# A change to a kernel

A Trainium2 kernel in Tile. Each change is traced through the code before it is run; then its result is given, and at the end why.

## The inputs

From the reference program:

~~~python
D_MODEL = 2048
BATCH = 1
SEQ = 256
DEPTH = 1
HEAD_DIM = 128
N_HEADS_A = 8
N_HEADS_B = 8
MIX_WIDTH = (N_HEADS_A + N_HEADS_B) * HEAD_DIM
KV_RANK = 256
IDX_HEADS = 16
IDX_DIM = 64
TOPK_MAX = 256
N_BUCKETS = 32
MAX_DISTANCE = 128
D_FF = 5632
CONV_WIDTH = 3
Q_BLOCK = 128
EPS = 1e-6
COL_SIZES = (
    N_HEADS_A * HEAD_DIM,
    KV_RANK,
    IDX_HEADS * IDX_DIM,
    IDX_DIM,
    IDX_HEADS,
    N_HEADS_B * HEAD_DIM,
    N_HEADS_B * HEAD_DIM,
    N_HEADS_B * HEAD_DIM,
    N_HEADS_B,
)
D_IN = sum(COL_SIZES)
kernel_name = 'hymba_dsa_fox_convffn_layer'
_drawn_inputs = setup_inputs
def setup_inputs(seed: int = 0) -> dict:
    key = jax.random.key(seed)
    ks = jax.random.split(key, 15)
    f32 = jnp.float32
    n = lambda k, s: jax.random.normal(k, s, f32)
    return {
        'x': n(ks[0], (BATCH, SEQ, D_MODEL)),
        'w_in': n(ks[1], (DEPTH, D_MODEL, D_IN)) * D_MODEL ** -0.5,
        'kv_norm_g': 1.0 + 0.02 * n(ks[2], (DEPTH, KV_RANK)),
        'w_uk': n(ks[3], (DEPTH, N_HEADS_A, HEAD_DIM, KV_RANK)) * KV_RANK ** -0.5,
        'w_uv': n(ks[4], (DEPTH, N_HEADS_A, KV_RANK, HEAD_DIM)) * KV_RANK ** -0.5,
        't5_table': 0.5 * n(ks[5], (N_BUCKETS, N_HEADS_A)),
        'fgate_b': 3.0 + 0.1 * n(ks[6], (DEPTH, N_HEADS_B)),
        'w_o': n(ks[7], (DEPTH, MIX_WIDTH, D_MODEL)) * MIX_WIDTH ** -0.5,
        'norm1_g': 1.0 + 0.02 * n(ks[8], (DEPTH, D_MODEL)),
        'norm2_g': 1.0 + 0.02 * n(ks[9], (DEPTH, D_MODEL)),
        'w_up': n(ks[10], (DEPTH, D_MODEL, 2 * D_FF)) * D_MODEL ** -0.5,
        'conv_w': 0.5 * n(ks[11], (DEPTH, CONV_WIDTH, 2 * D_FF)),
        'conv_b': 0.02 * n(ks[12], (DEPTH, 2 * D_FF)),
        'w_down': n(ks[13], (DEPTH, D_FF, D_MODEL)) * D_FF ** -0.5,
        'final_g': 1.0 + 0.02 * n(ks[14], (D_MODEL,)),
    }
def setup_inputs(seed=0):
    import zlib
    import numpy as np
    out = dict(_drawn_inputs(seed))
    spreads = {}
    factors = {'kv_norm_g': 8.0, 'fgate_b': 35.696, 'norm2_g': 4.828, 'conv_b': 4.455, 'final_g': 7.749}
    for name, (base, spread) in spreads.items():
        noise = np.random.default_rng([zlib.crc32(name.encode()), seed]).standard_normal(out[name].shape)
        drawn = base * np.exp(spread * noise) if base else spread * noise
        out[name] = __import__('jax').numpy.asarray(drawn.astype(out[name].dtype))
    for name, factor in factors.items():
        out[name] = (out[name] * factor).astype(out[name].dtype)
    return out
~~~

## The kernel

This version passes the check below.

~~~python
import math
from contextlib import ExitStack
import numpy as np
import concourse.bass as bass
import concourse.tile as tile
from concourse import mybir
from concourse._compat import with_exitstack
from concourse.masks import make_identity
F32 = mybir.dt.float32
F32R = mybir.dt.float32r
AF = mybir.ActivationFunctionType
ALU = mybir.AluOpType
T = 256
DM = 2048
KT = DM // 128
FF = 5632
FT = FF // 128
EPS = 1e-6
BIG = 1e30
HEADS = 8
NB, MAXD = 32, 128
G1, G2, GF, KVG, FB, CW, CB = 0, 16, 32, 48, 50, 51, 51 + 264
NVEC = CB + 88
NG = CW
RAW, WB, LOOK = 3, 4, 2
MANUAL = ("PE", "Activation", "DVE", "Pool")
@with_exitstack
def layer(ctx: ExitStack, tc: tile.TileContext, xT: bass.AP, vec: bass.AP, onehot: bass.AP,
          table: bass.AP, win: bass.AP, wkv: bass.AP, wo: bass.AP, wup: bass.AP, wdn: bass.AP,
          out: bass.AP):
    nc = tc.nc
    pe, act, dve, pool = nc.tensor, nc.scalar, nc.vector, nc.gpsimd
    PSUM = bass.MemoryType.PSUM
    const = ctx.enter_context(tc.tile_pool(name="const", bufs=1))
    wpool = ctx.enter_context(tc.tile_pool(name="weights", bufs=1))
    tmp = ctx.enter_context(tc.tile_pool(name="tmp", bufs=2))
    psa = ctx.enter_context(tc.tile_pool(name="psa", bufs=3, space=PSUM))
    psb = ctx.enter_context(tc.tile_pool(name="psb", bufs=5, space=PSUM))
    dram = ctx.enter_context(tc.tile_pool(name="dram", bufs=1, space=bass.MemoryType.DRAM))
    ctx.enter_context(tc.manual_schedule(engines={getattr(mybir.EngineType, e) for e in MANUAL}))
    def f32(ap):
        return ap.bitcast(F32)
    clock = [0.0]
    queue = []
    def step(job):
        try:
            job[0] = max(clock[0], job[0]) + next(job[1])
        except StopIteration:
            queue.remove(job)
    def due():
        return min(queue, key=lambda j: j[0])
    def tick(ns):
        clock[0] += ns
        while queue and due()[0] <= clock[0]:
            step(due())
    def later(gen, lag=0):
        job = [clock[0] + lag, gen]
        queue.append(job)
        return job
    def finish(*jobs):
        while any(j in queue for j in jobs):
            step(due())
    def wait(*jobs):
        while any(j in queue for j in jobs):
            yield 200
    vt = const.tile([128, NVEC], F32, name="vt")
    x_sb = const.tile([128, KT, T], F32, name="x_sb")
    xg = const.tile([128, KT, 2, T], F32R, name="xg")
    ident = const.tile([128, 128], F32, name="ident")
    ones = const.tile([128, 2], F32, name="ones")
    mhalf = const.tile([128, 2], F32, name="mhalf")
    dve.memset(ones, 1.0)
    act.activation(mhalf, ones, AF.Copy, scale=-0.5)
    def split(h, l, src, scale=None, n=T):
        if scale is None:
            act.activation(h, src, AF.Copy)
            yield 250 + n * 0.85
            dve.tensor_sub(l, src, f32(h))
        else:
            act.activation(h, src, AF.Copy, scale=scale)
            yield 250 + n * 0.85
            dve.scalar_tensor_tensor(l, src, scale, f32(h), op0=ALU.mult, op1=ALU.subtract)
        yield 200 + n * 1.1
    class Stream:
        def __init__(self):
            self.loads, self.pieces, self.split, self.loaded, self.taken = [], [], 0, 0, 0
            self.ready, self.jobs = [], []
        def add(self, src, n, before=None, cuts=None):
            for o in range(0, n, 1024):
                self.pieces.append((len(self.loads), o, min(1024, n - o), before))
            self.loads.append((src, n, cuts))
        def load(self, upto):
            while self.loaded <= min(upto, len(self.loads) - 1):
                src, n, cuts = self.loads[self.loaded]
                raw = wpool.tile([128, 2048], F32, name="raw", bufs=RAW)
                self.loads[self.loaded] = raw
                cuts = cuts or [(0, n, None)]
                for o, e, other in cuts:
                    if other:
                        other()
                    nc.sync.dma_start(raw[:, o:e], src[:, o:e])
                self.loaded += 1
        def prepare(self, upto):
            yield from wait(*self.jobs[:-1])
            while self.split <= min(upto, len(self.pieces) - 1):
                e, o, n, before = self.pieces[self.split]
                if o == 0:
                    self.load(e + RAW - 1)
                wh = wpool.tile([128, 1024], F32R, name="wh", bufs=WB)
                wl = wpool.tile([128, 1024], F32R, name="wl", bufs=WB)
                if before:
                    yield from before(o // 1024)
                raw = self.loads[e]
                for c in range(0, n, 512 if self.split < 2 else 1024):
                    m = min(512 if self.split < 2 else 1024, n - c)
                    yield from split(wh[:, c:c + m], wl[:, c:c + m], raw[:, o + c:o + c + m], n=m)
                self.ready.append((wh, wl))
                self.split += 1
        def take(self):
            self.jobs = self.jobs[-1:]
            self.jobs.append(later(self.prepare(self.taken + LOOK)))
            while len(self.ready) <= self.taken:
                step(due())
            self.taken += 1
            return self.ready[self.taken - 1]
    ws = Stream()
    def mac(acc, wh, wl, r, first, last):
        pe.matmul(acc, wh, r, start=first, stop=False, skip_group_check=True)
        pe.matmul(acc[:, 0], wl, r[:, 0], start=False, stop=last, skip_group_check=True)
    def evict(acc, out=None):
        t = tmp.tile([128, T], F32, name="ev_t")
        act.activation(t, acc[:, 1], AF.Copy)
        yield 550
        u = tmp.tile([128, T], F32, name="ev_u", bufs=3) if out is None else out
        dve.tensor_add(u, acc[:, 0], t)
        yield 500
        return u
    def proj(n, rhs):
        acc = psa.tile([128, 2, T], F32, name="acc")
        for k in range(n):
            if k % 8 == 0:
                wh, wl = ws.take()
            c = slice(k % 8 * 128, k % 8 * 128 + 128)
            mac(acc, wh[:, c], wl[:, c], rhs(k), k == 0, k == n - 1)
            tick(325)
        return acc
    def xrhs(k):
        return xg[:, k]
    def token_scale(sqsums, width):
        ps = psb.tile([128, 512], F32, name="att")
        for tt in range(2):
            for n, q in enumerate(sqsums):
                pe.matmul(ps[:, tt:tt + 1], q[:, tt * 128:tt * 128 + 128], ones[:, 0:1],
                          start=(n == 0), stop=(n == len(sqsums) - 1))
        yield 700
        v = tmp.tile([128, 2], F32, name="ts_v")
        dve.tensor_scalar(v, ps[:, 0:2], 1.0 / width, EPS, op0=ALU.mult, op1=ALU.add)
        yield 200
        r = tmp.tile([128, 2], F32, name="ts_r")
        e = tmp.tile([128, 2], F32, name="ts_e")
        pool.tensor_tensor(r, v, mhalf, op=ALU.pow)
        yield 850
        r2 = tmp.tile([128, 2], F32, name="ts_r2")
        dve.tensor_mul(e, r, r)
        dve.scalar_tensor_tensor(e, v, -0.5, e, op0=ALU.mult, op1=ALU.mult)
        dve.scalar_tensor_tensor(r2, e, 1.5, r, op0=ALU.add, op1=ALU.mult)
        yield 800
        return r2
    def along_free(r):
        ps = psb.tile([128, 512], F32, name="att")
        for tt in range(2):
            pe.matmul(ps[:, tt * 128:tt * 128 + 128], r[:, tt:tt + 1].to_broadcast([128, 128]), ident,
                      start=True, stop=True)
        yield 900
        return ps[:, :T]
    with ExitStack() as mctx:
        mixp = mctx.enter_context(tc.tile_pool(name="mixp", bufs=1))
        mix = mixp.tile([128, 16, 2, T], F32R, name="mix")
        with ExitStack() as actx:
            ap1 = actx.enter_context(tc.tile_pool(name="ap1", bufs=1))
            ap2 = actx.enter_context(tc.tile_pool(name="ap2", bufs=2))
            sq = ap1.tile([128, T], F32, name="sqsum")
            rs1 = ap1.tile([128, 2], F32, name="rs1")
            rb = ap1.tile([128, T], F32, name="rb")
            rbq = ap1.tile([128, T], F32, name="rbq")
            def squares(c):
                s4 = ap1.tile([128, 4, T], F32, name="s4", tag="e0")
                act.activation(s4, x_sb[:, 4 * c:4 * c + 4], AF.Square)
                yield 1200
                p4 = sq if c == 0 else tmp.tile([128, T], F32, name="p4", bufs=1)
                dve.tensor_reduce(p4, s4.rearrange("p k t -> p t k"), axis=mybir.AxisListType.X, op=ALU.add)
                yield 1300
                if c:
                    pool.tensor_add(sq, sq, p4)
                    yield 900
            def norm1():
                yield from wait(*sqjobs)
                r = yield from token_scale([sq], DM)
                dve.tensor_copy(rs1, r)
                ps = yield from along_free(r)
                act.activation(rb, ps, AF.Copy)
                act.activation(rbq, ps, AF.Copy, scale=128.0 ** -0.5)
                yield 900
            sqjobs = []
            def split_x(c):
                def before(n):
                    for k in (4 * c + 2 * n, 4 * c + 2 * n + 1):
                        yield from split(xg[:, k, 0], xg[:, k, 1], x_sb[:, k], vt[:, G1 + k:G1 + k + 1])
                    if n == 1:
                        sqjobs.append(later(squares(c), 800))
                return before
            def load_x(a, b):
                def go():
                    nc.sync.dma_start(x_sb[:, a:b], xT[:, a:b])
                    if a == 0:
                        nc.scalar.dma_start(vt[:, :NG], vec[:, :NG])
                return go
            ws.add(win[0], 2048, split_x(0), [(0, 512, load_x(0, 2)), (512, 1024, None), (1024, 2048, load_x(2, 4))])
            for c in range(1, 4):
                ws.add(win[c], 2048, split_x(c), [(0, 2048, load_x(4 * c, 4 * c + 4))])
            for n in range(4, 35):
                ws.add(win[n], 2048)
            ws.add(wkv[0], 1024)
            for pr in range(4):
                ws.add(win[35 + 2 * pr], 2048)
                if pr < 3:
                    ws.add(wkv[pr + 1], 1024)
                ws.add(win[36 + 2 * pr], 2048)
            for n in range(16):
                ws.add(wo[n], 2048)
            for n in range(88):
                ws.add(wup[n], 2048)
            for n in range(16):
                for c in (0, 2048, 4096):
                    m = min(2048, FF - c)
                    ws.add(wdn[n][:, c:c + m], m)
            ws.load(1)
            nc.scalar.dma_start(vt[:, NG:], vec[:, NG:])
            make_identity(nc, ident)
            accs = [psa.tile([128, 2, T], F32, name="acc") for _ in range(3)]
            accs.append(psb.tile([128, 2, T], F32, name="att"))
            s = ap1.tile([128, T], F32, name="s")
            kx = ap1.tile([128, 2, 2, T], F32R, name="kx")
            sm = ap1.tile([128, T], F32, name="sm")
            tm = ap1.tile([128, 2, 128], F32, name="tm")
            tn = ap1.tile([128, 2, 8], F32, name="tn")
            nhl = ap1.tile([128, 2, T], F32R, name="nhl")
            pool.memset(f32(kx), 0.0)
            pool.memset(sm, 0.0)
            def per_token():
                ps = psb.tile([128, 512], F32, name="att")
                for tt in range(2):
                    pe.transpose(ps[:, tt * 128:tt * 128 + 128], sm[:, tt * 128:tt * 128 + 128], ident)
                yield 700
                return ps[:, :256].rearrange("p (a c) -> p a c", a=2)
            def index_keys(acc):
                u = yield from evict(acc)
                yield from wait(n1)
                dve.tensor_mul(s, u, rb)
                yield 500
                dve.scalar_tensor_tensor(sm[64:80], s[64:80], 1.0 / 32.0, rb[64:80], op0=ALU.mult, op1=ALU.mult)
                yield from split(kx[0:64, 0, 0], kx[0:64, 1, 0], s[0:64])
                nc.sync.dma_start(f32(kx)[64:128, :, 1], f32(kx)[0:64, :, 0])
                ps = yield from per_token()
                act.activation(tm, ps, AF.Copy)
                yield 600
            def gates():
                yield from wait(mj)
                G = slice(96, 104)
                gw = ap1.tile([128, 5, T], F32, name="gw", tag="e0")
                z, ab, y, y2, pl = (gw[G, n] for n in range(5))
                e = ab
                P1, P2 = 1000, 900
                pool.tensor_scalar(z, s[G], vt[G, FB:FB + 1], None, op0=ALU.add)
                yield P1
                pool.tensor_scalar(y, z, -1.0, None, op0=ALU.mult)
                yield P1
                dve.tensor_tensor(ab, z, y, op=ALU.min)
                yield P2
                act.activation(e, ab, AF.Exp)
                yield 600
                pool.tensor_scalar(y2, e, 2.0, None, op0=ALU.add)
                yield P1
                dve.reciprocal(y, y2)
                yield 2500
                pool.tensor_mul(y, y, e)
                yield P2
                pool.tensor_mul(y2, y, y)
                yield P2
                pool.tensor_scalar(pl, y2, 2.0 / 17, 2.0 / 15, op0=ALU.mult, op1=ALU.add)
                yield P1
                for n in (13, 11, 9, 7, 5, 3, 1):
                    pool.tensor_mul(pl, pl, y2)
                    yield P2
                    pool.tensor_scalar(pl, pl, 2.0 / n, None, op0=ALU.add)
                    yield P1
                pool.tensor_mul(pl, pl, y)
                yield P2
                pool.tensor_scalar(z, z, -1.0, 0.0, op0=ALU.mult, op1=ALU.max)
                yield P1
                pool.tensor_add(pl, pl, z)
                pool.memset(ab, 1.0)
                yield P1
                dve.tensor_tensor_scan(sm[G], ab, pl, 0.0, ALU.mult, ALU.add)
                yield 900
                yield from split(nhl[:, 0], nhl[:, 1], sm)
                ps = yield from per_token()
                act.activation(tn, ps[:, :, 96:104], AF.Copy)
                yield 600
            av = ap1.tile([128, 4, T], F32, name="av", tag="e1")
            csq = [av[:, 2 + rt] for rt in range(2)]
            cT = ap1.tile([128, 2, 2, T], F32R, name="cT")
            def latent_half(rt, acc):
                u = yield from evict(acc)
                yield from wait(n1)
                dve.tensor_mul(av[:, rt], u, rb)
                yield 500
                act.activation(csq[rt], av[:, rt], AF.Square)
                yield 550
            def latent():
                yield from wait(*lj)
                r = yield from token_scale(csq, 256)
                rc = yield from along_free(r)
                for rt in range(2):
                    dve.scalar_tensor_tensor(av[:, rt], av[:, rt], vt[:, KVG + rt:KVG + rt + 1], rc,
                                             op0=ALU.mult, op1=ALU.mult)
                    yield 500
                for rt in range(2):
                    yield from split(cT[:, rt, 0], cT[:, rt, 1], av[:, rt])
            tdd = dram.tile([HEADS, 128, 384], F32, name="tdd")
            def t5():
                oh = ap2.tile([NB, 384], F32, name="oh", tag="p")
                nc.sync.dma_start(oh, onehot)
                tb = ap2.tile([NB, HEADS], F32, name="tb", tag="st")
                nc.sync.dma_start(tb, table)
                yield 10000
                ps = psb.tile([128, 512], F32, name="att")
                pe.matmul(ps[:HEADS, :384], tb, oh, start=True, stop=True)
                yield 1000
                td = ap2.tile([HEADS, 384], F32, name="td", tag="p")
                act.activation(td, ps[:HEADS, :384], AF.Copy)
                yield 1000
                nc.sync.dma_start(tdd[0:HEADS], td[:, None, :].to_broadcast([HEADS, 128, 384]))
            sc = ap1.tile([128, 384], F32, name="sc")
            def causal(t, fill):
                v = t[:, 128:384].rearrange("p (b j) -> p b j", b=2)
                pool.affine_select(v, v, pattern=[[0, 2], [-1, 128]], compare_op=ALU.is_ge, fill=fill,
                                   base=0, channel_multiplier=1)
            def query(acc, scale, box):
                u = yield from evict(acc)
                if scale is not None:
                    pool.tensor_mul(u, u, scale)
                    yield 850
                q = ap2.tile([128, 2, T], F32R, name="qk", bufs=4)
                yield from split(q[:, 0], q[:, 1], u)
                box.append(q)
            def index_scores(i, acc):
                box = []
                yield from query(acc, None, box)
                qi = box[0]
                yield from wait(mj)
                if i:
                    yield from wait(ij[i - 1])
                for tt in (1, 0):
                    nk = 128 + 128 * tt
                    d = psb.tile([128, 512], F32, name="att")
                    dv = d[:, :2 * nk].rearrange("p (a k) -> p a k", a=2)
                    ts = slice(tt * 128, tt * 128 + 128)
                    pe.matmul(dv, qi[:, 0, ts], kx[:, 0, :, :nk], start=True, stop=False)
                    pe.matmul(dv, qi[:, 0, ts], kx[:, 1, :, :nk], start=False, stop=False)
                    pe.matmul(dv, qi[:, 1, ts], kx[:, 0, :, :nk], start=False, stop=True)
                    yield 300 + 2.7 * nk
                    rl = ap2.tile([128, 512], F32, name="rl", tag="kk", bufs=4)
                    act.activation(rl[:, :2 * nk], d[:, :2 * nk], AF.Relu)
                    yield 350 + 1.7 * nk
                    o = sc[:, 0:256] if tt else sc[:, 256:384]
                    for a in range(2):
                        w = tm[:, tt, 64 + 2 * i + a:65 + 2 * i + a]
                        r = rl[:, a * nk:a * nk + nk]
                        if i == 0 and a == 0:
                            dve.tensor_scalar(o, r, w, None, op0=ALU.mult)
                        else:
                            dve.scalar_tensor_tensor(o, r, w, o, op0=ALU.mult, op1=ALU.add)
            wk = ap1.tile([128, 384], F32, name="wk")
            m8 = ap1.tile([128, 16], F32, name="m8")
            mb = ap1.tile([128, 384], F32, name="mb")
            def topk():
                yield from wait(*ij)
                yield 800
                causal(sc, -3e38)
                yield 1000
                for r in range(8):
                    for tt in (1, 0):
                        c = slice(0, 256) if tt else slice(256, 384)
                        src = wk if r else sc
                        dve.max(m8[:, tt * 8:tt * 8 + 8], src[:, c])
                        dve.match_replace(wk[:, c], m8[:, tt * 8:tt * 8 + 8], src[:, c], -3e38)
                        yield 1500
                dve.tensor_tensor(mb, wk, sc, op=ALU.is_equal)
                dve.tensor_scalar(mb, mb, -BIG, None, op0=ALU.mult)
            pts = []
            def head(q, k, comb, v, col, slot):
                lg = psb.tile([128, 512], F32, name="att")
                for tt in range(2):
                    ts = slice(tt * 128, tt * 128 + 128)
                    o = lg[:, tt * T:tt * T + T]
                    pe.matmul(o, q[:, 0, ts], k[:, 0], start=True, stop=False)
                    pe.matmul(o, q[:, 0, ts], k[:, 1], start=False, stop=False)
                    pe.matmul(o, q[:, 1, ts], k[:, 0], start=False, stop=True)
                yield 900
                p = ap2.tile([128, 384], F32, name="p")
                st = ap2.tile([128, 8], F32, name="st")
                parts = ((0, 256, 256, 0), (1, 0, 128, 256))
                for i, o, n, w in parts:
                    dve.tensor_tensor_reduce(out=p[:, w:w + n], in0=lg[:, o:o + n], in1=comb[:, w:w + n],
                                             op0=ALU.add, op1=ALU.min, scale=-1.0, scalar=3e38,
                                             accum_out=st[:, i:i + 1])
                yield 500
                for i, o, n, w in parts:
                    act.activation(p[:, w:w + n], p[:, w:w + n], AF.Exp, bias=st[:, i:i + 1], scale=-1.0,
                                   accum_out=st[:, 2 + i:3 + i])
                yield 1150
                dve.reciprocal(st[:, 4:6], st[:, 2:4])
                dve.tensor_scalar(p[:, 0:256], p[:, 0:256], st[:, 4:5], None, op0=ALU.mult)
                dve.tensor_scalar(p[:, 256:384], p[:, 256:384], st[:, 5:6], None, op0=ALU.mult)
                yield 900
                tp = psb.tile([128, 512], F32, name="att")
                for dst, s_ in ((128, 128), (256, 256), (384, 0)):
                    pe.transpose(tp[:, dst:dst + 128], p[:, s_:s_ + 128], ident)
                yield 950
                ph, pl_ = pts[slot % 2]
                yield from split(ph[:, 128:], pl_[:, 128:], tp[:, 128:], n=384)
                o = psb.tile([128, 512], F32, name="att")
                n = 0
                for kt, w in ((0, 256), (1, 0)):
                    for a, b in ((0, ph), (0, pl_), (1, ph)):
                        pe.matmul(o[:, :T], v[:, a, kt, col:col + 128], b[:, w:w + 256],
                                  start=(n == 0), stop=(n == 5))
                        n += 1
                yield 900
                yield from split(mix[:, slot, 0], mix[:, slot, 1], o[:, :T])
            def keys_values(wh, wl, box):
                wh, wl = (w.rearrange("p (a m c) -> p a m c", a=2, m=2) for w in (wh, wl))
                os_ = []
                for hh in range(2):
                    c = slice(hh * 128, hh * 128 + 128)
                    o = psb.tile([128, 512], F32, name="att")
                    n = 0
                    for rt in range(2):
                        for w, b in ((wh, 0), (wh, 1), (wl, 0)):
                            pe.matmul(o[:, :T], w[:, 0, rt, c], cT[:, rt, b], start=(n == 0), stop=(n == 5))
                            n += 1
                    yield 900
                    t = ap2.tile([128, 2, T], F32R, name="kk", tag="kk", bufs=4)
                    box.append(t)
                    yield from split(t[:, 0], t[:, 1], o[:, :T])
                o = psb.tile([128, 512], F32, name="att")
                for tt in range(2):
                    ts = slice(tt * 128, tt * 128 + 128)
                    n = 0
                    for rt in range(2):
                        for w, b in ((wh, 0), (wh, 1), (wl, 0)):
                            pe.matmul(o[:, tt * T:tt * T + T], cT[:, rt, b, ts], w[:, 1, rt, :],
                                      start=(n == 0), stop=(n == 5))
                            n += 1
                yield 1600
                v = ap2.tile([128, 2, 2, 256], F32R, name="v")
                box.append(v)
                yield from split(v[:, 0], v[:, 1], o.rearrange("p (a c) -> p a c", a=2), n=512)
            later(t5(), 6000)
            for c in range(4):
                if c < 3:
                    for n in range(2):
                        wh, wl = ws.take()
                        for j in range(2):
                            for f in range(4):
                                w = slice((4 * j + f) * 128, (4 * j + f) * 128 + 128)
                                k = 4 * c + 2 * n + j
                                mac(accs[f], wh[:, w], wl[:, w], xg[:, k], k == 0, False)
                                tick(325)
                else:
                    p = [ws.take(), ws.take()]
                    n1 = later(norm1())
                    for f in range(4):
                        for j in range(4):
                            wh, wl = p[j // 2]
                            w = slice((j % 2 * 4 + f) * 128, (j % 2 * 4 + f) * 128 + 128)
                            mac(accs[f], wh[:, w], wl[:, w], xg[:, 12 + j], False, j == 3)
                            tick(325)
                        if f == 0:
                            mj = later(index_keys(accs[0]))
                            later(gates(), 1000)
                        elif f == 3:
                            ij = [later(index_scores(0, accs[3]))]
                        else:
                            lj = (lj if f == 2 else []) + [later(latent_half(f - 1, accs[f]))]
            lat = later(latent(), 1000)
            identr = ap1.tile([128, 128], F32R, name="identr")
            act.activation(identr, ident, AF.Copy)
            for i in range(1, 8):
                ij.append(later(index_scores(i, proj(KT, xrhs))))
            tk = later(topk())
            def values(accs, v):
                for tt in range(2):
                    yield from split(v[:, 0, tt], v[:, 1, tt], accs[tt][:, 0], rs1[:, tt:tt + 1])
            def decay(cb, h):
                nk = psb.tile([128, 512], F32, name="att")
                sel = identr[:, 96 + h:97 + h].to_broadcast([128, 128])
                pe.matmul(nk[:, :T], sel, nhl[:, 0], start=True, stop=False)
                pe.matmul(nk[:, :T], sel, nhl[:, 1], start=False, stop=True)
                yield 500
                for tt, w, n in ((1, 0, 256), (0, 256, 128)):
                    dve.tensor_scalar(cb[:, w:w + n], nk[:, :n], tn[:, tt, h:h + 1], None, op0=ALU.subtract)
                yield 800
                causal(cb, -BIG)
            def head_b(acc, qbox, qjob, cb, djob, v, vjob, col, slot):
                box = []
                yield from query(acc, rb, box)
                yield from wait(qjob, djob, vjob)
                yield from head(qbox[0], box[0], cb, v, col, slot)
            for pr in range(4):
                accs = [psa.tile([128, 2, T], F32, name="acc") for _ in range(2)]
                for k in range(KT):
                    if k % 4 == 0:
                        wh, wl = ws.take()
                    c = slice(k % 4 * 256, k % 4 * 256 + 256)
                    for tt in range(2):
                        ts = slice(tt * 128, tt * 128 + 128)
                        a = accs[tt][:, 0]
                        pe.matmul(a, xg[:, k, 0, ts], wh[:, c], start=(k == 0), stop=False)
                        pe.matmul(a, xg[:, k, 0, ts], wl[:, c], start=False, stop=False)
                        pe.matmul(a, xg[:, k, 1, ts], wh[:, c], start=False, stop=(k == KT - 1))
                        tick(327)
                v = ap2.tile([128, 2, 2, 256], F32R, name="v")
                vjob = later(values(accs, v))
                if pr == 0:
                    for n in range(2):
                        hl = ap1.tile([128, 2, 512], F32R, name=f"pt{n}", tag=f"e{n}")
                        pool.memset(f32(hl)[:, :, :128], 0.0)
                        pts.append((hl[:, 0], hl[:, 1]))
                for hh in range(2):
                    h = 2 * pr + hh
                    cb = ap2.tile([128, 384], F32, name="comb")
                    djob = later(decay(cb, h), 1000)
                    acc = proj(KT, xrhs)
                    qbox = []
                    qjob = later(query(acc, rbq, qbox))
                    acc = proj(KT, xrhs)
                    later(head_b(acc, qbox, qjob, cb, djob, v, vjob, hh * 128, h))
            def bias(cb, h):
                for w, n, j in ((0, 256, 0), (256, 128, 128)):
                    nc.sync.dma_start(cb[:, w:w + n], bass.AP(
                        tensor=tdd.tensor, offset=tdd.offset + h * 128 * 384 + 127 + j, ap=[[383, 128], [1, n]]))
                yield 4000
                pool.tensor_add(cb, cb, mb)
            def head_a(acc, cb, bjob, kv, kvjob, hh, slot):
                box = []
                yield from query(acc, rbq, box)
                yield from wait(bjob, kvjob)
                yield from head(box[0], kv[hh], cb, kv[2], hh * 128, slot)
            finish(lat, tk)
            kv = []
            kvjob = later(keys_values(*ws.take(), kv))
            jobs = []
            for pr in range(4):
                for hh in range(2):
                    h = 2 * pr + hh
                    cb = ap2.tile([128, 384], F32, name="comb")
                    bjob = later(bias(cb, h))
                    acc = proj(KT, xrhs)
                    jobs.append(later(head_a(acc, cb, bjob, kv, kvjob, hh, 8 + h)))
                    if hh == 0 and pr < 3:
                        kv2 = []
                        kvjob2 = later(keys_values(*ws.take(), kv2), 2500)
                kv, kvjob = kv2, kvjob2
            wo_accs = [psa.tile([128, 2, T], F32, name="acc") for _ in range(2)]
            last = []
            for o in range(2):
                for k in range(14):
                    if k % 8 == 0:
                        wh, wl = ws.take()
                    c = slice(k % 8 * 128, k % 8 * 128 + 128)
                    if k > 7:
                        finish(jobs[k - 8])
                    mac(wo_accs[o], wh[:, c], wl[:, c], mix[:, k], k == 0, False)
                    tick(325)
                last.append((wh, wl))
            for k in (14, 15):
                finish(jobs[k - 8])
                for o, (wh, wl) in enumerate(last):
                    c = slice((k - 8) * 128, (k - 7) * 128)
                    mac(wo_accs[o], wh[:, c], wl[:, c], mix[:, k], False, k == 15)
                    tick(325)
        ssq = const.tile([128, T], F32, name="ssq")
        def residual(o, acc, up):
            u = yield from evict(acc)
            x = x_sb[:, o]
            dve.tensor_add(x, x, u)
            yield 500
            if up:
                yield from split(xg[:, o, 0], xg[:, o, 1], x, vt[:, G2 + o:G2 + o + 1])
            q = tmp.tile([128, T], F32, name="p4", bufs=1)
            act.activation(ssq if o == 0 else q, x, AF.Square)
            yield 550
            if o:
                pool.tensor_add(ssq, ssq, q)
                yield 850
            if not up:
                dve.tensor_scalar(x, x, vt[:, GF + o:GF + o + 1], None, op0=ALU.mult)
        xj = [later(residual(o, wo_accs[o], True), 200 * o) for o in range(2)]
        for o in range(2, 16):
            xj.append(later(residual(o, proj(KT, lambda k: mix[:, k]), True)))
    with ExitStack() as fctx:
        fp = fctx.enter_context(tc.tile_pool(name="fp", bufs=1))
        fw = fctx.enter_context(tc.tile_pool(name="fw", bufs=2))
        rb2 = fp.tile([128, T], F32, name="rb2")
        def norm2():
            yield from wait(*xj)
            r = yield from token_scale([ssq], DM)
            ps = yield from along_free(r)
            act.activation(rb2, ps, AF.Copy)
            yield 550
        n2 = later(norm2())
        g = fp.tile([128, FT, 2, T], F32R, name="g")
        us = [fp.tile([128, T + 2], F32, name=f"us{n}") for n in range(2)]
        for u in us:
            pool.memset(u[:, 0:2], 0.0)
        def conv(f, acc, gate):
            s_ = yield from evict(acc)
            yield from wait(n2)
            u = us[f % 2]
            pool.tensor_mul(u[:, 2:], s_, rb2)
            yield 850
            c = fw.tile([128, T], F32, name=f"conv{f % 2}", bufs=2 - f % 2)
            act.activation(c, u[:, 2:], AF.Identity, scale=vt[:, CW + 3 * f + 2:CW + 3 * f + 3],
                           bias=vt[:, CB + f:CB + f + 1])
            yield 550
            for j in (1, 0):
                dve.scalar_tensor_tensor(c, u[:, j:j + T], vt[:, CW + 3 * f + j:CW + 3 * f + j + 1], c,
                                         op0=ALU.mult, op1=ALU.add)
            yield 900
            if gate is None:
                act.activation(c, c, AF.Silu)
                yield 550
                boxes[f].append(c)
            else:
                gj, gbox = gate
                yield from wait(gj)
                pool.tensor_mul(c, gbox[0], c)
                yield 850
                yield from split(g[:, f // 2, 0], g[:, f // 2, 1], c)
        boxes = {}
        gj = []
        def hrhs(k):
            finish(xj[k])
            return xg[:, k]
        for i in range(FT):
            boxes[2 * i] = []
            gate = later(conv(2 * i, proj(KT, hrhs), None))
            gj.append(later(conv(2 * i + 1, proj(KT, hrhs), (gate, boxes[2 * i]))))
        def grhs(k):
            finish(gj[k])
            return g[:, k]
        oj = []
        for o in range(15):
            oj.append(later(residual(o, proj(FT, grhs), False)))
        acc = psa.tile([128, 2, T], F32, name="acc")[:, 0]
        for k in range(FT):
            if k % 8 == 0:
                wh, wl = ws.take()
            w = slice(k % 8 * 128, k % 8 * 128 + 128)
            pe.matmul(acc, wh[:, w], g[:, k, 0], start=(k == 0), stop=False)
            pe.matmul(acc, wh[:, w], g[:, k, 1], start=False, stop=False)
            pe.matmul(acc, wl[:, w], g[:, k, 0], start=False, stop=(k == FT - 1))
            tick(327)
        finish(*oj)
        x = x_sb[:, 15]
        dve.tensor_add(x, acc, x)
        q = tmp.tile([128, T], F32, name="p4", bufs=1)
        act.activation(q, x, AF.Square)
        box = []
        def norm3():
            r = yield from token_scale([ssq, q], DM)
            ps = yield from along_free(r)
            box.append(ps)
        n3 = later(norm3())
        dve.tensor_scalar(x, x, vt[:, GF + 15:GF + 16], None, op0=ALU.mult)
        finish(n3)
        rb3 = box[0]
        for a, b in ((0, 1), (1, 2), (2, 4), (4, 8), (8, 12), (12, 16)):
            dve.tensor_tensor(x_sb[:, a:b], rb3[:, None, :].to_broadcast([128, b - a, T]), x_sb[:, a:b], op=ALU.mult)
            nc.sync.dma_start(out[:, a:b], x_sb[:, a:b])
def _bucket(n):
    n = np.asarray(n)
    ex = NB // 2
    nf = np.maximum(n, 1).astype(np.float32)
    large = ex + (np.log(nf / np.float32(ex)) / np.float32(math.log(MAXD / ex))
                  * np.float32(NB - ex)).astype(np.int32)
    return np.where(n < ex, n, np.minimum(large, NB - 1))
def _layout(i):
    f = lambda n: np.asarray(i[n])
    asc = np.ascontiguousarray
    def tiles(w, n):
        k, c = w.shape
        return asc(w.reshape(k // 128, 128, c // n, n).transpose(2, 1, 0, 3).reshape(c // n, 128, k // 128 * n))
    def cols(v):
        return v.reshape(-1, 128).T
    w = f("w_in")[0]
    cut = np.cumsum([1024, 256, 1024, 64, 16, 1024, 1024, 1024])
    aq, akv, aiq, aik, aiw, bq, bk, bv, bf = np.split(w, cut, axis=1)
    misc = np.zeros((DM, 128), np.float32)
    misc[:, 0:64], misc[:, 64:80], misc[:, 96:104] = aik, aiw, bf
    bqt, bkt = tiles(bq, 128), tiles(bk, 128)
    bvt = tiles(bv, 256).reshape(4, 128, 2, 2048).transpose(0, 2, 1, 3)
    aiqt = tiles(aiq, 128)
    first = np.concatenate([tiles(misc, 128), tiles(akv, 128), aiqt[:1]])
    first = first.reshape(4, 128, 4, 4, 128).transpose(2, 1, 3, 0, 4).reshape(4, 128, 2048)
    parts = [first, aiqt[1:]]
    for p in range(4):
        parts += [bvt[p], bqt[2 * p:2 * p + 1], bkt[2 * p:2 * p + 1], bqt[2 * p + 1:2 * p + 2], bkt[2 * p + 1:2 * p + 2]]
    parts.append(tiles(aq, 128))
    win = asc(np.concatenate(parts))
    uk = f("w_uk")[0].reshape(4, 2, 128, 2, 128).transpose(0, 4, 3, 1, 2)
    uv = f("w_uv")[0].reshape(4, 2, 2, 128, 128).transpose(0, 3, 2, 1, 4)
    wkv = asc(np.stack([uk, uv], axis=2).reshape(4, 128, 1024))
    wo = f("w_o")[0]
    wo = tiles(np.concatenate([wo[1024:], wo[:1024]]), 128)
    def pairs(a):
        s = a.shape[:-1]
        return np.swapaxes(a.reshape(s + (2, FT, 128)), -3, -2).reshape(s + (2 * FF,))
    wup = tiles(pairs(f("w_up")[0]), 128)
    wdn = tiles(f("w_down")[0], 128)
    vec = np.zeros((128, NVEC), np.float32)
    vec[:, G1:G1 + 16], vec[:, G2:G2 + 16], vec[:, GF:GF + 16] = (
        cols(f("norm1_g")[0]), cols(f("norm2_g")[0]), cols(f("final_g")))
    vec[:, KVG:KVG + 2] = cols(f("kv_norm_g")[0])
    vec[96:104, FB] = f("fgate_b")[0]
    vec[:, CW:CW + 264] = pairs(f("conv_w")[0]).reshape(3, 88, 128).transpose(2, 1, 0).reshape(128, 264)
    vec[:, CB:CB + 88] = cols(pairs(f("conv_b")[0]))
    dist = np.maximum(255 - np.arange(384), 0)
    onehot = (np.arange(NB)[:, None] == _bucket(dist)[None]).astype(np.float32)
    xT = asc(f("x")[0].T.reshape(KT, 128, T).transpose(1, 0, 2))
    return {"xT": xT, "vec": vec, "onehot": onehot, "table": asc(f("t5_table")), "win": win, "wkv": wkv,
            "wo": wo, "wup": wup, "wdn": wdn}
def kernel(**inputs):
    import concourse.bacc as _bacc
    import concourse.tile as _tile
    from concourse.bass_utils import run_bass_kernel_spmd as _run
    arrays = _layout(inputs)
    nc = _bacc.Bacc("TRN2", target_bir_lowering=False, num_devices=1)
    args = [nc.dram_tensor(n, a.shape, mybir.dt.from_np(a.dtype), kind="ExternalInput").ap()
            for n, a in arrays.items()]
    args.append(nc.dram_tensor("out", (128, KT, T), F32, kind="ExternalOutput").ap())
    with _tile.TileContext(nc) as tc:
        layer(tc, *args)
    r = _run(nc, [arrays], core_ids=[0])
    got = r.results[0]["out"]
    return np.ascontiguousarray(got.transpose(2, 1, 0).reshape(1, T, DM))
~~~

## The check

Each version is built for the chip and then run in the instruction-level simulator with its race detector on. The run must end, and the outputs must be finite and agree with the reference within bounds. A version can fail by a data race, a semaphore race, a deadlock, NaN or inf, wrong values, a read of memory that it has not written, or a refusal by the build. The simulator fills memory that was never written with NaN and refuses most reads of bytes that still belong to an earlier tile. Tile gives a tile its slot at its first write; tiles of one tag take their slots in the order in which the code first writes them, while other ready work may be reordered; a deadlock over slots is found when the kernel is built.

## Change 1, to the kernel above

~~~diff
--- before.py
+++ after.py
@@ -44,7 +44,7 @@
     queue = []
     def step(job):
         try:
-            job[0] = max(clock[0], job[0]) + next(job[1])
+            job[0] += next(job[1])
         except StopIteration:
             queue.remove(job)
     def due():
@@ -53,13 +53,16 @@
         clock[0] += ns
         while queue and due()[0] <= clock[0]:
             step(due())
+    def advance():
+        clock[0] = max(clock[0], due()[0])
+        step(due())
     def later(gen, lag=0):
         job = [clock[0] + lag, gen]
         queue.append(job)
         return job
     def finish(*jobs):
         while any(j in queue for j in jobs):
-            step(due())
+            advance()
     def wait(*jobs):
         while any(j in queue for j in jobs):
             yield 200
@@ -83,8 +86,8 @@
         yield 200 + n * 1.1
     class Stream:
         def __init__(self):
-            self.loads, self.pieces, self.split, self.loaded, self.taken = [], [], 0, 0, 0
-            self.ready, self.jobs = [], []
+            self.loads, self.pieces, self.loaded, self.taken = [], [], 0, 0
+            self.ready = {}
         def add(self, src, n, before=None, cuts=None):
             for o in range(0, n, 1024):
                 self.pieces.append((len(self.loads), o, min(1024, n - o), before))
@@ -100,29 +103,31 @@
                         other()
                     nc.sync.dma_start(raw[:, o:e], src[:, o:e])
                 self.loaded += 1
-        def prepare(self, upto):
-            yield from wait(*self.jobs[:-1])
-            while self.split <= min(upto, len(self.pieces) - 1):
-                e, o, n, before = self.pieces[self.split]
-                if o == 0:
-                    self.load(e + RAW - 1)
-                wh = wpool.tile([128, 1024], F32R, name="wh", bufs=WB)
-                wl = wpool.tile([128, 1024], F32R, name="wl", bufs=WB)
-                if before:
-                    yield from before(o // 1024)
-                raw = self.loads[e]
-                for c in range(0, n, 512 if self.split < 2 else 1024):
-                    m = min(512 if self.split < 2 else 1024, n - c)
-                    yield from split(wh[:, c:c + m], wl[:, c:c + m], raw[:, o + c:o + c + m], n=m)
-                self.ready.append((wh, wl))
-                self.split += 1
+        def prepare(self, i):
+            e, o, n, before = self.pieces[i]
+            if o == 0:
+                self.load(e + RAW - 1)
+            wh = wpool.tile([128, 1024], F32R, name="wh", bufs=WB)
+            wl = wpool.tile([128, 1024], F32R, name="wl", bufs=WB)
+            if before:
+                yield from before(o // 1024)
+            raw = self.loads[e]
+            m = 512 if i < 2 else n
+            for c in range(0, n, m):
+                act.activation(wh[:, c:c + m], raw[:, o + c:o + c + m], AF.Copy)
+            yield 300 + n * 0.85
+            for c in range(0, n, m):
+                dve.tensor_sub(wl[:, c:c + m], raw[:, o + c:o + c + m], f32(wh)[:, c:c + m])
+            self.ready[i] = (wh, wl)
         def take(self):
-            self.jobs = self.jobs[-1:]
-            self.jobs.append(later(self.prepare(self.taken + LOOK)))
-            while len(self.ready) <= self.taken:
-                step(due())
+            i = self.taken
             self.taken += 1
-            return self.ready[self.taken - 1]
+            for n in range(LOOK + 1) if i == 0 else [LOOK]:
+                if i + n < len(self.pieces):
+                    later(self.prepare(i + n), 100 * n)
+            while i not in self.ready:
+                advance()
+            return self.ready.pop(i)
     ws = Stream()
     def mac(acc, wh, wl, r, first, last):
         pe.matmul(acc, wh, r, start=first, stop=False, skip_group_check=True)
@@ -254,9 +259,9 @@
                 yield 700
                 return ps[:, :256].rearrange("p (a c) -> p a c", a=2)
             def index_keys(acc):
-                u = yield from evict(acc)
+                yield from evict(acc, s)
                 yield from wait(n1)
-                dve.tensor_mul(s, u, rb)
+                dve.tensor_mul(s, s, rb)
                 yield 500
                 dve.scalar_tensor_tensor(sm[64:80], s[64:80], 1.0 / 32.0, rb[64:80], op0=ALU.mult, op1=ALU.mult)
                 yield from split(kx[0:64, 0, 0], kx[0:64, 1, 0], s[0:64])
@@ -311,9 +316,9 @@
             csq = [av[:, 2 + rt] for rt in range(2)]
             cT = ap1.tile([128, 2, 2, T], F32R, name="cT")
             def latent_half(rt, acc):
-                u = yield from evict(acc)
+                yield from evict(acc, av[:, rt])
                 yield from wait(n1)
-                dve.tensor_mul(av[:, rt], u, rb)
+                dve.tensor_mul(av[:, rt], av[:, rt], rb)
                 yield 500
                 act.activation(csq[rt], av[:, rt], AF.Square)
                 yield 550
~~~

### Trace

1. The hunks in order.
- `step`: a job's due time becomes `job[0] += next(job[1])`, no longer lifted to `clock[0]`. Touches only the emission order.
- `advance()`: new; lifts `clock[0]` to the due job's time, then steps it. Used in `finish` and `take`.
- `Stream.__init__`: drops `split` and `jobs`; `ready` becomes a dict.
- `prepare(i)`/`take`: one job per piece, no `wait(*self.jobs[:-1])`; lags 0, 100, 200 at i=0, then 200. Touches tags `raw` (3 slots), `wh`, `wl` (4 slots each), `xg`, `x_sb`, `vt`.
- `index_keys`: evicts straight into `s`, scales in place.
- `latent_half`: evicts straight into `av[:, rt]` (tag e1), scales in place.

2. What order means here. Python emission order is the program order from which Tile derives dependencies, and `manual_schedule` names PE, ACT, DVE and Pool. A read emitted before its writer reads unwritten or old bytes. A slot request emitted on one of these four engines ahead of the instruction that frees the slot blocks that engine's queue. Both are tested below.

3. First `take`, i=0. `ws.load(1)` has loaded raw0, raw1 and x 0..7. Jobs: prepare(0) at 0, prepare(1) at 100, prepare(2) at 200.
- prepare(0): `load(2)` brings raw2 and x 8..11. `before(0)` splits k=0,1; each `split` yields 467.6 and 481.6, so 949.2 per k. ACT copies of wh at 1898, DVE subs at 1898+300+870=3069.
- prepare(1): k=2,3; wh at 1998, `squares(0)` queued, wl at 3169.
- prepare(2): e=1, o=0, `load(3)` requests a fourth `raw` tile at time 200, with x 12..15 loaded just before. k=4,5; wl at 3269.

Does raw3 take raw0's slot before raw0's readers are emitted? The DMA is emitted at 200, while raw0's readers come at 1898 to 3169. The release of raw0 depends on all its accessors, so the raw3 DMA waits on SP. Those readers and the copies ahead of them need raw0, x 0..5 and `vt[:, :NG]`, all issued earlier. SP is not in `MANUAL`. No cycle arises from this wait.

4. Is `xg` written before the matmuls read it? Piece 2c+n carries `before(n)`, which writes k=4c+2n and 4c+2n+1 inside the same job, ahead of `self.ready[i] = ...`. `take` returns only when `i in self.ready`. The matmuls use `k = 4 * c + 2 * n + j`, matching. For c=3 both pieces 6 and 7 are taken before k=12..15 are read. `x_sb` for c=3 was loaded at step 3. Closed by the `while i not in self.ready` loop.

5. `self.loads[e]` must be a tile when read. Piece i with o=1024 follows the piece with o=0, and load e was already issued two loads earlier by `load(e + RAW - 1)`. The wkv pieces (n=1024) and the last wdn piece (FF−4096=1536: pieces 1024 and 512) give `m = n`, one copy each. Indices stay in range.

6. `wh`/`wl` slots. At take(i), prepare(i+2) is queued. Live tiles: i, i+1, i+2, plus i−1 in the double take. At take(7), `p` holds 6 and 7, and prepare(8), prepare(9) are queued: 4 slots. Piece 10 is queued at take(8), after all matmuls on 6 and 7 are emitted. First-write order is kept: pieces 0..7 each spend 1898 in `before`; take(6) returns only after prepare(6) and, by earlier due time, the wh write of 7 precedes that of 8 only if prepare(7) started more than 1898 earlier. prepare(7) is queued at take(5), then 8 macs tick 2600 before take(6). Closed.
Deferred users: `keys_values(*ws.take(), kv2), 2500` holds piece j while its matmuls are emitted over 2500 + 2·(900+949) ≈ 6200. A slot is wanted by j+4, queued at take(j+2), after only 8 macs (2600) plus 200 lag. So ACT's copy into wh(j+4) is emitted at about 2800 to 3000, before keys_values ends.

7. Follow that. Count again: 4 slots. take(j) queues j+2, take(j+1) queues j+3, take(j+2) queues j+4. take(j+1) comes right after take(j), take(j+2) at +2600 or later. The ACT write of wh(j+4) is emitted at about +2800. keys_values emits its first 6 matmuls at +2500, then at +3400 `split(t[:, 0], ...)` on ACT, then the hh=1 matmuls at +4349, then the value matmuls at about +6200, the last readers of wh(j). If no other slot of `wh` came free, ACT would block at wh(j+4) until those PE matmuls finish. Do those matmuls need ACT work queued later? They need `psb` slots (5 of tag `att`) and, in PE order, all earlier PE work. PE work between includes take(j+2)'s macs (weights ready earlier) and head_a matmuls. head_a for the previous head, queued at about 0, runs evict to 1050, Pool to 1900, split to 2849, its `lg` matmuls at 2849; q's ACT copy at 1900 precedes the block. At 3749 DVE reduce, at 4249 ACT `Exp`, at 5399 DVE scaling, at 6299 `pe.transpose`. The value matmuls fall at 2500+2·1849=6198, just ahead of 6299.

8. Remaining PE work before +6198. take(j+3) at +5200 starts the next proj, needing wh(j+3), written at +200, and a `psa` slot whose freeing evict was emitted earlier. take(j+4) falls at +7800, after 6198. `psb` slots: `lg`, o(hh0), o(hh1), o(v) plus the tail of an earlier head. The earlier head (queued −5200) has `tp` at +1099, split to about +3250, `o` at +3250, its split on ACT at +4150. That `o` matmul needs `ph`, whose ACT copy at +2049 precedes the block. Unfreed while ACT is blocked: o(prev head), `lg`, o(hh0), o(hh1), o(v) = 5 tiles; `tp` is freed by ACT at 2049 and DVE at 2625. Exactly 5 slots suffice on these times. The old clock lifting added delays of up to 325 per step; removing it only shortens keys_values. If `advance` in take lifts the clock, the block moves later. DVE: in that case the wl(j+4) sub at about +3970 would block DVE too; PE work before 6198 needs no later DVE result.

9. In-place evictions. `s` is wholly written by `dve.tensor_add(u, acc[:, 0], t)`; `yield from wait(n1)` keeps the `rb` read behind norm1. `av[:, rt]` likewise; `av[:, 2+rt]` is written by Square before `latent` reads it after `wait(*lj)`. Tag e1's next tile `pt1` is memset at pr=0, long after `latent`. Tag e0: `gw` is first written after `wait(mj)`, which follows n1 and so all `squares`. `norm1`'s `wait(*sqjobs)` is evaluated after take(7), when all four jobs are listed.

10. Stale due times. `wait` now polls in 200 steps of job time; `due()` still picks the minimum, so awaited jobs progress. `sc` accumulation is chained by `wait(ij[i - 1])`; `us[f % 2]` reuse is 10400 apart.

11. Weighing. No read precedes its writer, and no arithmetic changes. The only possible fault is a slot deadlock around `keys_values`, where step 8 counts exactly 5 `att` tiles on estimated times. The riskiest new access is the wh copy of piece j+4, closed, even if it had to wait for j's slot, by the value matmuls being emitted ahead of the transpose at 6299. A pass is expected, with deadlock the next most likely.

Verdict before the run: it passes the check (chance of passing: 60 in 100).

### Result

The version passed the check.

## Why change 1 passed

A near version deadlocked:

~~~text
DeadlockException: Deadlock detected!
Tile ev_u_411 (needed by I-412, InstTensorTensor from kernel.py::140) is waiting for a slot of tag 'ev_u' (without tag= or offset=, a tile's tag is its name) of pool 'tmp' (bufs=3); all of that tag's slots are held by ev_u_354, ev_u_367, ev_u_387.
Tile raw_489 (needed by I-490, InstDMACopy from kernel.py::104) is waiting for a slot of tag 'raw' (without tag= or offset=, a tile's tag is its name) of pool 'weights' (bufs=3); all of that tag's slots are held by raw_267, raw_325, raw_404.
If the tiles on a line above must be live at the same time, raise bufs= for their tag or give some of them another tag.
[cut]
~~~

From that version to this one:

~~~diff
--- before.py
+++ after.py
@@ -260,7 +260,7 @@
                 return ps[:, :256].rearrange("p (a c) -> p a c", a=2)
             def index_keys(acc):
-                u = yield from evict(acc)
+                yield from evict(acc, s)
                 yield from wait(n1)
-                dve.tensor_mul(s, u, rb)
+                dve.tensor_mul(s, s, rb)
                 yield 500
                 dve.scalar_tensor_tensor(sm[64:80], s[64:80], 1.0 / 32.0, rb[64:80], op0=ALU.mult, op1=ALU.mult)
@@ -317,7 +317,7 @@
             cT = ap1.tile([128, 2, 2, T], F32R, name="cT")
             def latent_half(rt, acc):
-                u = yield from evict(acc)
+                yield from evict(acc, av[:, rt])
                 yield from wait(n1)
-                dve.tensor_mul(av[:, rt], u, rb)
+                dve.tensor_mul(av[:, rt], av[:, rt], rb)
                 yield 500
                 act.activation(csq[rt], av[:, rt], AF.Square)
~~~

The weak point is tag `ev_u` (`bufs=3`). The four first accumulators finish 1300 apart. In the near version `index_keys` and both `latent_half` jobs each took an `ev_u` tile and then held it at `yield from wait(n1)`. These are likely ev_u_354, ev_u_367 and ev_u_387.

The `evict` in `index_scores(0, ...)` then wants a fourth tile, likely ev_u_411 for I-412, `dve.tensor_add(u, acc[:, 0], t)`. On the yields, that add comes 5750 after `n1` is queued, while `norm1` ends near 7750. The three holders are freed by `dve.tensor_mul(..., u, rb)`, which is emitted later on the same manually ordered DVE, so the wait is a cycle. The raw_489 line is likely a consequence, since `raw` is also read by DVE subtractions queued behind that add.

The rule comes from the code and the message: when every slot of a tag is held across a wait, the next tile's writer must not be emitted ahead of the freeing readers on the same manually ordered engine. `evict(acc, s)` and `evict(acc, av[:, rt])` allocate no `ev_u` tile, so the fourth eviction finds a slot free.

The original kernel had the same holding lines. Likely its `take` froze `clock[0]`, so `squares(3)` was emitted early and `norm1` (4350 of yields) ended before 5750 (not run in isolation). The deadlock yields no program, and the simulator pass settles nothing about the chip.

The trace in hindsight. The pass was reached without its deciding reason. No step counted `ev_u`: step 1 left that tag out, and step 9 checked the in-place evictions for write-before-read and for tags e1 and e0, not for `ev_u`. Step 11 looked for a deadlock only around `keys_values` and missed what the new timing does to `ev_u`. The near version had the same schedule and stopped on `ev_u`, with 4 tiles wanted against 3 slots; the last two hunks remove 3 of them.

The times in steps 3, 7 and 8 recount correctly (3069, 6198, 6299). Step 8's count of 5 unfreed `att` tiles, repeated in step 11, is one too many even if ACT blocked at wh(j+4): `lg` is read only by the DVE reduce at 3749, which needs no ACT work queued behind that copy and comes before the wl(j+4) sub at 3970, so 4 tiles would stay held against 5 slots. Step 8 rested on estimated times. The pass settles that doubt and step 3's early `raw` request: neither deadlocks in this version.

To carry over. When a change retimes a software emission queue over manually ordered engines, count for each small-`bufs` tag how many tiles are held across a `wait`. Check that the next allocation's writer is not emitted ahead of the readers that free a slot on the same engine.
